# A change to a kernel

A Trainium2 kernel in raw Bass. Each change is traced through the code before it is run; then its result is given, and at the end why.

## The inputs

From the reference program:

~~~python
D_MODEL = 1024
BATCH = 1
SEQ = 512
DEPTH = 2
GRID_W = 64
CTX_LEN = 256
N_MIXERS = 4
F32 = jnp.float32
RMS_EPS = 1e-6
L2_EPS = 1e-6
ROPE_BASE = 10000.0
NA_HEADS = 16
NA_HEAD_DIM = D_MODEL // NA_HEADS
NA_WIN_ROWS = 8
NA_WIN_COLS = 16
GDN_HEADS = 8
GDN_HEAD_DIM = D_MODEL // GDN_HEADS
GDN_WIDTH = GDN_HEADS * GDN_HEAD_DIM
GDN_CONV = 3
GDN_CHUNK = 64
DIFF_HEADS = 8
DIFF_HEAD_DIM = D_MODEL // (2 * DIFF_HEADS)
DIFF_Q_BLOCK = 128
HY_ORDER = 2
HY_CONV = 3
HY_EMB_DIM = 33
HY_FILTER_WIDTH = 64
HY_MAX_DECAY = math.log(1e-2) / 0.3
HY_MIN_DECAY = math.log(1e-2) / 1.5
FFN_DIM = 2816
MOE_EXPERTS = 8
MOE_TOP_K = 2
MOE_FFN_DIM = 1408
kernel_name = 'hybrid_latent_diffusion_block'
~~~

The reference program's inputs, by name, type and shape:

~~~text
x: float32 [1, 512, 1024]
c: float32 [1, 1024]
ctx: float32 [1, 256, 1024]
c_ctx: float32 [1024]
ada_w: float32 [2, 1024, 6144]
ada_b: float32 [2, 6144]
norm_g: float32 [2, 2, 1024]
na_w_qkv: float32 [1024, 3072]
na_q_norm: float32 [64]
na_k_norm: float32 [64]
na_rpb: float32 [16, 15, 31]
na_w_o: float32 [1024, 1024]
gdn_w_qkv: float32 [1024, 3072]
gdn_conv: float32 [3, 3072]
gdn_w_gate: float32 [1024, 1024]
gdn_w_beta: float32 [2, 1024, 8]
gdn_w_decay: float32 [2, 1024, 8]
gdn_a_log: float32 [2, 8]
gdn_dt_bias: float32 [2, 8]
gdn_out_norm: float32 [128]
gdn_w_o: float32 [1024, 1024]
diff_w_qkv: float32 [1024, 3072]
diff_q_norm: float32 [64]
diff_k_norm: float32 [64]
diff_lambda: float32 [4, 64]
diff_out_norm: float32 [128]
diff_w_o: float32 [1024, 1024]
hy_w_in: float32 [1024, 3072]
hy_conv: float32 [3, 3072]
hy_filt_w1: float32 [33, 64]
hy_filt_b1: float32 [64]
hy_filt_freq: float32 [2, 64]
hy_filt_w2: float32 [64, 64]
hy_filt_b2: float32 [64]
hy_filt_w3: float32 [64, 4096]
hy_filt_b3: float32 [4096]
hy_skip: float32 [2, 1024]
hy_w_o: float32 [1024, 1024]
ffn_w_in: float32 [1, 1024, 5632]
ffn_w_out: float32 [1, 2816, 1024]
moe_router: float32 [1, 1024, 8]
moe_w_in: float32 [1, 8, 1024, 2816]
moe_w_out: float32 [1, 8, 1408, 1024]
~~~

## The kernel

This version passes the check below. Parts that the changes do not touch are left out, as marked.

~~~python
from contextlib import ExitStack
import numpy as np
import concourse.bass as bass
from concourse import mybir
F32 = mybir.dt.float32
U32 = mybir.dt.uint32
ALU = mybir.AluOpType
ACT = mybir.ActivationFunctionType
AX = mybir.AxisListType
P = 128
D = 1024
KD = D // P
CTX, LAT = 256, 512
TOK = CTX + LAT
GRID_R, GRID_C = 8, 64
BANK = 512
EPS = 1e-6
# ... lines 18 to 34 left out
GH, GD = 8, 128
CH = 64
C_IDENT = 0
C_MEAN = C_IDENT + P
C_HALF = C_MEAN + P
C_ONES = C_HALF + P
C_WMASK = C_ONES + P
C_CUMF = C_WMASK + 96
C_CUMB = C_CUMF + P
C_BLK = C_CUMB + P
# ... lines 45 to 97 left out
S_CONV = S_QN + 2
S_WBD = S_CONV + 72
# ... lines 100 to 139 left out
    m.ring = sb("weight_ring", SLOTS * SLOT)
    m.work = sb("work", 19500)
    m.const = sb("constants", C_ALL)
    m.small = sb("small_inputs", S_ALL)
# ... lines 144 to 149 left out
    m.H = m.ht[:, :].rearrange("p (k t) -> p k t", k=KD)
# ... lines 151 to 155 left out
def const(m, at, cols=P):
    return m.const[:, at:at + cols]
def semaphores(m, phase, names):
    return [m.ctx.enter_context(m.nc.semaphore(f"{phase}_{n}")) for n in names.split()]
# ... lines 160 to 166 left out
def load_and_modulation(m):
# ... lines 168 to 176 left out
    ident = const(m, C_IDENT)
# ... lines 178 to 334 left out
def neighbourhood_attention(m, ahead):
# ... lines 336 to 345 left out
    def area(cols):
        at[0] += cols
        assert at[0] <= 19500 - 2 * BIAS_RUN
        return cut(m, at[0] - cols, cols)
# ... lines 350 to 358 left out
    S = area(4 * BANK).rearrange("p (s h n) -> p s h n", s=2, h=2)
# ... lines 360 to 362 left out
    ident = const(m, C_IDENT)
# ... lines 364 to 369 left out
    BATCHES = ((0, 4), (4, 6))
    NORM = {3: 0, 5: 1}
    ADA_SLABS = 2
# ... lines 373 to 390 left out
    with nc.Block() as block:
        @block.sync
        def _(sp):
# ... lines 394 to 398 left out
            def body(i, u, pair, more):
# ... lines 400 to 405 left out
                for j in range(ADA_SLABS):
                    s, _, _, before = ada_steps[u * ADA_SLABS + j]
# ... lines 408 to 573 left out
        def _(act):
# ... lines 575 to 580 left out
            def take_root(batch, pair):
                t0, t1 = BATCHES[batch]
# ... lines 583 to 630 left out
        def _(dve):
# ... lines 632 to 638 left out
            def scale(batch, pair):
                t0, t1 = BATCHES[batch]
# ... lines 641 to 714 left out
def ring_steps(n_slabs, n_slots):
    steps = []
    for j in range(n_slabs):
        same = [x for x in range(n_slabs) if x % n_slots == j % n_slots]
        at = same.index(j)
        before = n_slabs + same[at - 1] + 1 if at else same[-1] + 1
# ... lines 721 to 729 left out
def project_to_residual(m, name, layer, first, load=None):
# ... lines 731 to 734 left out
    with nc.Block() as block:
# ... lines 736 to 740 left out
        def _(pe):
            for g in range(KD):
# ... lines 743 to 745 left out
                ws = slot(m, g // 4).rearrange("p (k n) -> p k n", k=KD)
# ... lines 747 to 911 left out
def experts(m):
# ... lines 913 to 929 left out
    def area(cols):
        at[0] += cols
        assert at[0] <= 19500
        return cut(m, at[0] - cols, cols)
# ... lines 934 to 948 left out
    small = area(4 * 4).rearrange("p (w t) -> p w t", w=4)
# ... lines 950 to 963 left out
    ident = const(m, C_IDENT)
    B = m.psum
# ... lines 966 to 980 left out
    with nc.Block() as block:
# ... lines 982 to 1177 left out
        def _(dve):
# ... lines 1179 to 1212 left out
            def of(c, r):
                return table[:, c, r * EXPERTS:(r + 1) * EXPERTS, :].rearrange("p e t -> p t e")
# ... lines 1215 to 1286 left out
class Steps:
# ... lines 1288 to 1292 left out
    def step(self, name):
        assert self.names[self.next] == name, (self.names[self.next], name)
        self.next = (self.next + 1) % len(self.names)
        return 1
    def after(self, head, name):
        return head * len(self.names) + len(self.names) + self.names.index(name) + 1
    def before(self, head, name):
        return head * len(self.names) + self.names.index(name) + 1
LEVELS = 6
PROBLEMS = 12
TILES = 6
# ... lines 1304 to 1313 left out
        sp.dma_start(W[:, s], wq[:, s, :, bass.ds(h * P, P)]).then_inc(m.gdn_w_in, 16)
def delta_net_ahead(m):
    m.gdn_w_in, = semaphores(m, "gdn", "w_in")
    return lambda sp: load_head_weights(m, sp, 0)
# ... lines 1318 to 1324 stand in the diff
            at[0] += cols
            return cut(m, at[0] - cols, cols)
        at[1] += cols
        assert at[1] <= SLOTS * SLOT
        return m.ring[:, at[1] - cols:at[1]]
# ... lines 1330 to 1335 left out
    sq_q, sq_o = area(LAT), area(LAT)
    o_sum, o_f = area(LAT), area(LAT)
    K, V = tiles(TILES), tiles(TILES)
    vb, kb, kd = tiles(PROBLEMS), tiles(PROBLEMS), tiles(PROBLEMS)
    EG, QE = tiles(8), tiles(8)
    S, DM = tiles(PROBLEMS, CH), tiles(PROBLEMS, CH)
    A, T, U, AM, Y = (tiles(PROBLEMS, CH) for _ in range(5))
    AT, qk = tiles(8, CH), tiles(8, CH)
    cu, wt = tiles(PROBLEMS), tiles(PROBLEMS)
    state = tiles(2)
    k_sq = tiles(TILES)
    G_, GC, BETA, BEG, EKD, CE = range(6)
    COEFS = 7
    coef = area(COEFS * GH * PROBLEMS).rearrange("p (c h n) -> p c h n", c=COEFS, h=GH)
# ... lines 1350 to 1360 stand in the diff
    small = m.small
    B = m.psum
    wg = dram["gdn_w_gate"].rearrange("(k p) n -> p k n", p=P)
    W = slot(m, 0).rearrange("p (s k n) -> p s k n", s=4, k=KD)
    conv_w = small[:, S_CONV:S_CONV + 72].rearrange("p (g h w) -> p g h w", g=3, h=GH)
    cum = (const(m, C_CUMF), const(m, C_CUMB))
    cum64 = (const(m, C_CUM64F, CH), const(m, C_CUM64B, CH))
    strict64 = (const(m, C_STRICTF, CH), const(m, C_STRICTB, CH))
    lev = (C_LEVF, C_LEVB)
    HALF_ROWS = (slice(0, CH), slice(CH, P))
    def blocks(b, n, at_=0):
        return B[b][:, at_:at_ + n * CH].rearrange("p (n t) -> p n t", n=n)
    def of(d):
        return slice(TILES * d, TILES * d + TILES)
    def spread(col, n, cols):
        return col.unsqueeze(2).broadcast_to([P, n, cols])
    def same(mask, n):
        return mask.unsqueeze(1).broadcast_to([P, n, CH])
    CONV = (("kc", uk[:, LAT:TOK], 3, 0, CTX, 1), ("vc", uv[:, LAT:TOK], 3, CTX, CTX, 2), ("k", uk[:, 0:LAT], 0, 0, LAT, 1),
            ("q", uq[:, 0:LAT], 1, 0, LAT, 0), ("v", uv[:, 0:LAT], 2, 0, LAT, 2))
# ... lines 1381 to 1393 stand in the diff
        pe_scan += [f"ws{s}.{d}" for d in range(2)] + (["gate"] if s == 10 else [])
        if s < 11:
            pe_scan += [f"kv{s}.{d}" for d in range(2)]
# ... lines 1397 to 1412 stand in the diff
        dve_scan += [f"vn{s}.{d}" for d in range(2)] + ([f"st{s}.{d}" for d in range(2)] if s < 11 else [])
    dve_scan += ["o", "arg_o", "inv_o", "normed", "out"]
    pool_names = ["S0", "S1", "dmk0", "dmk1", "kb0", "kb1", "am0.0", "am0.1", "am1.0", "am1.1", "am2.0", "am2.1", "qe0", "am3.0", "am3.1",
                  "qe1", "am4.0", "am4.1", "kd0", "am5.0", "am5.1", "kd1", "atm0", "atm1", "zero"]
    (pe_step, act_step, dve_step, pool_step, pe_scan_step, act_scan_step, dve_scan_step) = semaphores(
        m, "gdn", "pe_step act_step dve_step pool_step pe_scan_step act_scan_step dve_scan_step")
    TE, SC, VE, GP = Steps(pe_step, pe_names), Steps(act_step, act_names), Steps(dve_step, dve_names), Steps(pool_step, pool_names)
# ... lines 1420 to 1426 stand in the diff
        @block.sync
        def _(sp):
            def body(h, prep, scan):
                if prep and scan:
                    sp.wait_ge(pe_step, TE.before(h, "v"))
                    load_head_weights(m, sp, h)
                if scan:
                    sp.wait_ge(pe_scan_step, TS.before(h - 1, "gate"))
                    sp.dma_start(W[:, 3], wg[:, :, bass.ds((h - 1) * P, P)]).then_inc(gate_in, 16)
            turns(sp, body)
        @block.tensor
# ... lines 1438 to 1459 stand in the diff
                return mm
            def body(h, prep, scan):
                first = not scan
                def ws(s):
                    if not scan:
                        return
                    if s == 0:
                        pe.wait_ge(act_step, SC.before(h, "wt1b"))
                        pe.wait_ge(dve_step, VE.before(h, "cu1b"))
                        pe.wait_ge(pool_step, GP.before(h, "zero"))
                    for d in range(2):
                        _, t, half = scan_step(s, d)
                        c = HALF_ROWS[half]
                        if s:
                            pe.wait_ge(dve_scan_step, VS.before(h, f"st{s - 1}.{d}"))
                        nc.tensor.matmul(B[SCAN + d][c, 0:P], wt[:, TILES * d + t, c], state[:, d, :], start=True, stop=True)\
                            .then_inc(pe_scan_step, TS.step(f"ws{s}.{d}"))
                    if s >= 4:
                        if s == 4 and prep:
                            pe.wait_ge(act_step, SC.after(h, "eg1"))
                        for d in range(2):
                            _, t, half = scan_step(s, d)
                            o0 = t * P + CH * half
                            nc.tensor.matmul(B[OUT + d][:, o0:o0 + CH], state[:, d, :], QE[:, 4 * d + t, HALF_ROWS[half]],
                                             start=True, stop=False)
                def kv(s):
                    if not scan:
                        return
                    for d in range(2):
                        _, t, half = scan_step(s, d)
                        c = HALF_ROWS[half]
                        pe.wait_ge(dve_scan_step, VS.before(h, f"vn{s}.{d}"))
                        if s < 11:
                            nc.tensor.matmul(B[SCAN + d][:, P:2 * P], kd[c, TILES * d + t, :], cu[c, TILES * d + t, :], start=True, stop=True)\
                                .then_inc(pe_scan_step, TS.step(f"kv{s}.{d}"))
                    if s >= 4:
                        for d in range(2):
                            _, t, half = scan_step(s, d)
                            c = HALF_ROWS[half]
                            o0 = t * P + CH * half
                            nc.tensor.matmul(B[OUT + d][:, o0:o0 + CH], cu[c, TILES * d + t, :], AT[c, 4 * d + t, :], start=False, stop=True)\
                                .then_inc(pe_scan_step, TS.step(f"o{s}.{d}"))
                def gate_part(k0, k1):
                    if not scan:
                        return
# ... lines 1505 to 1511 stand in the diff
                def norm_sums():
                    if not scan:
                        return
                    pe.wait_ge(act_scan_step, SS.before(h, "sq_o"))
                    for t in range(4):
                        mm = nc.tensor.matmul(B[OUT][:, t:t + 1], sq_o[:, t * P:(t + 1) * P], const(m, C_ONES, 1), start=True, stop=True)
                    mm.then_inc(pe_scan_step, TS.step("ss_o"))
                def norm_rows():
                    if not scan:
                        return
                    pe.wait_ge(dve_scan_step, VS.before(h, "inv_o"))
# ... lines 1523 to 1526 left out
                if not prep:
                    for s in range(STEPS):
                        ws(s)
                        if 7 <= s < 11:
                            gate_part(2 * (s - 7), 2 * (s - 7) + 2)
                        kv(s)
                    norm_sums()
# ... lines 1534 to 1540 stand in the diff
                    mm.then_inc(pe_step, TE.step(name))
# ... lines 1542 to 1577 stand in the diff
                ws(4)
                project(1, 0, 0, CTX, TOK, 2, 4)
                kv(4)
                pe.wait_ge(act_step, SC.after(h, "silu_k"))
# ... lines 1582 to 1584 left out
                mm.then_inc(pe_step, TE.step("kt"))
                pe.wait_ge(dve_step, VE.after(h, "right_vc"))
                for t in range(6):
                    for half, c in enumerate(HALF_ROWS):
                        kt = uk[:, t * P + CH * half:t * P + CH * half + CH]
                        mm = nc.tensor.matmul(blocks(3, TILES)[c, t, :], kt, kt, start=True, stop=True)
                mm.then_inc(pe_step, TE.step("kk"))
# ... lines 1592 to 1594 left out
                project(1, 0, 0, CTX, TOK, 6, 8).then_inc(pe_step, TE.step("q"))
                ws(6)
                pe.wait_ge(act_step, SC.after(h, "Kc"))
                project(2, 0, 2, CTX, TOK, 0, 2)
                kv(6)
                project(2, 0, 2, CTX, TOK, 2, 4)
                ws(7)
                pe.wait_ge(act_step, SC.after(h, "K"))
                pe.wait_ge(dve_step, VE.after(h, "ad0"))
                turn(0, T, 0, "at0")
                pe.wait_ge(dve_step, VE.after(h, "ad1"))
# ... lines 1606 to 1612 stand in the diff
                        mm = nc.tensor.matmul(blocks(3, 4)[c, t, :], uk[:, tok], uq[:, tok], start=True, stop=True)
                mm.then_inc(pe_step, TE.step("qk"))
                project(2, 0, 2, CTX, TOK, 6, 8).then_inc(pe_step, TE.step("v"))
                ws(8)
                gate_part(0, 2)
                kv(8)
                for d in range(2):
                    pe.wait_ge(dve_step, VE.after(h, f"T0.{d}"))
# ... lines 1621 to 1624 left out
                pe.wait_ge(act_step, SC.after(h, "silu_v"))
                pe.wait_ge(act_step, SC.after(h, "U1"))
# ... lines 1627 to 1629 left out
                mm.then_inc(pe_step, TE.step("vt"))
# ... lines 1631 to 1633 left out
                kv(10)
                def level(l):
                    for d in range(2):
                        pe.wait_ge(pool_step, GP.after(h, f"am{l}.{d}"))
                        if l == 1:
# ... lines 1639 to 1645 stand in the diff
                                                      start=True, stop=True)
                        mm.then_inc(pe_step, TE.step(f"y{l}.{d}"))
                        if l == 1:
# ... lines 1649 to 1677 stand in the diff
                    for n in range(TILES):
                        for half, c in enumerate(HALF_ROWS):
                            b = (1, 0)[d] + 2 * half
                            mm = nc.tensor.matmul(blocks(b, TILES)[:, n, :], kb[c, TILES * d + n, :], U[c, TILES * d + n, :],
                                                  start=True, stop=True)
# ... lines 1683 to 1689 stand in the diff
                            mm = nc.tensor.matmul(B[b][c, at_:at_ + P], U[c, TILES * d + n, :], vb[c, TILES * d + n, :], start=True, stop=True)
                    mm.then_inc(pe_step, TE.step(f"cu{d}"))
            turns(pe, body)
        @block.scalar
# ... lines 1694 to 1709 stand in the diff
            nc.scalar.activation(coef[:, EKD], coef[:, EKD], ACT.Exp).then_inc(pre_act, 1)
            def body(h, prep, scan):
                def take_o():
                    if scan:
                        act.wait_ge(pe_scan_step, TS.before(h, "o11.1"))
                        nc.scalar.copy(o_f, B[OUT][:, :]).then_inc(act_scan_step, SS.step("o_f"))
                def square_o():
                    if scan:
                        act.wait_ge(dve_scan_step, VS.before(h, "o"))
                        nc.scalar.activation(sq_o, o_sum, ACT.Square).then_inc(act_scan_step, SS.step("sq_o"))
                def root_o():
                    if scan:
                        act.wait_ge(dve_scan_step, VS.before(h, "arg_o"))
                        nc.scalar.activation(rstd_o, rstd_o, ACT.Sqrt, bias=const(m, C_EPS + 3, 1), scale=1.0 / GD)\
                            .then_inc(act_scan_step, SS.step("root_o"))
                def take_gate():
                    if scan:
                        act.wait_ge(pe_scan_step, TS.before(h, "gate"))
                        act.wait_ge(dve_scan_step, VS.before(h - 1, "out"))
# ... lines 1729 to 1735 left out
                def tap(name):
                    _, dst, b, c0, n, g = CONV_OF[name]
                    act.wait_ge(pe_step, TE.after(h, {"kc": "kvc", "vc": "kvc"}.get(name, name)))
                    nc.scalar.activation(dst, B[b][:, c0:c0 + n], ACT.Identity, scale=cw[:, g, 1:2]).then_inc(act_step, SC.step(f"tap_{name}"))
                def silu(name):
                    dst = CONV_OF[name][1]
                    act.wait_ge(dve_step, VE.after(h, f"right_{name}"))
                    nc.scalar.activation(dst, dst, ACT.Silu).then_inc(act_step, SC.step(f"silu_{name}"))
# ... lines 1744 to 1749 stand in the diff
                    nc.scalar.activation(EG[:, 4 * d:4 * d + 4, :], B[OUT + d][:, :].rearrange("p (n t) -> p n t", n=4), ACT.Exp)\
                        .then_inc(act_step, SC.step(f"eg{d}"))
# ... lines 1752 to 1761 stand in the diff
                for t in range(4):
                    op = nc.scalar.activation(k_sq[:, t, :], B[0][:, t * P:(t + 1) * P], ACT.Square, accum_out=ss_k[:, t:t + 1])
                op.then_inc(act_step, SC.step("sq_k"))
                nc.scalar.copy(K[:, 0:4, :], B[0][:, :].rearrange("p (n t) -> p n t", n=4)).then_inc(act_step, SC.step("K"))
                for t in range(2):
                    op = nc.scalar.activation(k_sq[:, 4 + t, :], B[2][:, t * P:(t + 1) * P], ACT.Square, accum_out=ss_k[:, 4 + t:5 + t])
                op.then_inc(act_step, SC.step("sq_kc"))
                nc.scalar.copy(K[:, 4:6, :], B[2][:, 0:2 * P].rearrange("p (n t) -> p n t", n=2)).then_inc(act_step, SC.step("Kc"))
                act.wait_ge(act_step, SC.after(h, "sq_kc"))
                nc.scalar.activation(ss_k, ss_k, ACT.Sqrt, bias=const(m, C_EPS, 1)).then_inc(act_step, SC.step("root_k"))
                tap("q")
                silu("q")
                act.wait_ge(act_step, SC.after(h, "silu_q"))
                nc.scalar.activation(sq_q, uq, ACT.Square).then_inc(act_step, SC.step("sq_q"))
                tap("v")
                silu("v")
                for d in range(2):
                    act.wait_ge(pe_step, TE.after(h, f"tt{d}"))
                    nc.scalar.copy(U[:, of(d), :], blocks(d, TILES)).then_inc(act_step, SC.step(f"U{d}"))
                act.wait_ge(pe_step, TE.after(h, "vt"))
                nc.scalar.copy(V[:, 0:4, :], B[2][:, :].rearrange("p (n t) -> p n t", n=4)).then_inc(act_step, SC.step("V"))
                nc.scalar.copy(V[:, 4:6, :], B[1][:, 0:2 * P].rearrange("p (n t) -> p n t", n=2)).then_inc(act_step, SC.step("Vc"))
                take_gate()
                for l in range(1, LEVELS):
                    for d in range(2):
                        act.wait_ge(pe_step, TE.after(h, f"y{l}.{d}"))
                        nc.scalar.copy(Y[:, of(d), :], blocks(2 * d, TILES)).then_inc(act_step, SC.step(f"Y{l}.{d}"))
# ... lines 1789 to 1800 left out
        def _(pool):
            pool.sem_inc(pool_step, GP.credit)
            def body(h, prep, scan):
# ... lines 1804 to 1830 left out
                pool.wait_ge(act_step, SC.after(h, "Kc"))
# ... lines 1832 to 1836 left out
                pool.wait_ge(act_step, SC.after(h, "silu_q"))
                if scan:
                    pool.wait_ge(pe_scan_step, TS.before(h, "o11.1"))
# ... lines 1840 to 1849 left out
                for d in range(2):
                    pool.wait_ge(dve_step, VE.after(h, f"qk{d}"))
                    nc.gpsimd.tensor_tensor(AT[:, 4 * d:4 * d + 4, :], qk[:, 4 * d:4 * d + 4, :], same(cum64[d], 4), ALU.mult)\
                        .then_inc(pool_step, GP.step(f"atm{d}"))
                nc.gpsimd.memset(state, 0.0).then_inc(pool_step, GP.step("zero"))
            turns(pool, body)
        @block.vector
# ... lines 1857 to 1864 stand in the diff
            dve.wait_ge(pre_dve, 2)
            nc.vector.tensor_scalar(z3, z2, -1.0, None, ALU.mult).then_inc(pre_dve, 1)
            dve.wait_ge(pre_dve, 3)
            nc.vector.tensor_tensor(z3, z3, z2, ALU.min).then_inc(pre_dve, 1)
# ... lines 1869 to 1875 stand in the diff
            dve.wait_ge(pre_dve, 7)
            for d in range(2):
# ... lines 1878 to 1889 stand in the diff
                def vn(s):
                    if not scan:
                        return
                    for d in range(2):
                        _, t, half = scan_step(s, d)
                        c, n = HALF_ROWS[half], TILES * d + t
                        dve.wait_ge(pe_scan_step, TS.before(h, f"ws{s}.{d}"))
                        nc.vector.tensor_tensor(cu[c, n, :], cu[c, n, :], B[SCAN + d][c, 0:P], ALU.subtract)\
                            .then_inc(dve_scan_step, VS.step(f"vn{s}.{d}"))
                def st(s):
                    if not scan:
                        return
                    for d in range(2):
                        _, t, half = scan_step(s, d)
                        n = TILES * d + t
                        dve.wait_ge(pe_scan_step, TS.before(h, f"kv{s}.{d}"))
                        nc.vector.scalar_tensor_tensor(out=state[:, d, :], in0=state[:, d, :], scalar=chunk_eg[:, half, n:n + 1],
                                                       in1=B[SCAN + d][:, P:2 * P], op0=ALU.mult, op1=ALU.add)\
                            .then_inc(dve_scan_step, VS.step(f"st{s}.{d}"))
                def conv(name):
                    _, dst, b, c0, n, g = CONV_OF[name]
                    dve.wait_ge(act_step, SC.after(h, "tap_vc" if b == 3 else f"tap_{name}"))
                    nc.vector.scalar_tensor_tensor(out=dst[:, 1:n], in0=B[b][:, c0:c0 + n - 1], scalar=cw[:, g, 0:1], in1=dst[:, 1:n],
                                                   op0=ALU.mult, op1=ALU.add).then_inc(dve_step, VE.step(f"left_{name}"))
                    dve.wait_ge(dve_step, VE.after(h, f"left_{name}"))
                    nc.vector.scalar_tensor_tensor(out=dst[:, 0:n - 1], in0=B[b][:, c0 + 1:c0 + n], scalar=cw[:, g, 2:3], in1=dst[:, 0:n - 1],
                                                   op0=ALU.mult, op1=ALU.add).then_inc(dve_step, VE.step(f"right_{name}"))
                def value_rows(r):
                    n0 = 3 * r
                    t0 = n0 % TILES
                    dve.wait_ge(act_step, SC.after(h, "Vc"))
                    nc.vector.tensor_tensor(vb[:, n0:n0 + 3, :], V[:, t0:t0 + 3, :], spread(hc[:, BETA, n0:n0 + 3], 3, P), ALU.mult)\
                        .then_inc(dve_step, VE.step(f"vb{r}"))
                def sum_o():
                    if scan:
                        dve.wait_ge(act_scan_step, SS.before(h, "o_f"))
# ... lines 1926 to 1935 stand in the diff
                        nc.vector.reciprocal(rstd_o, rstd_o).then_inc(dve_scan_step, VS.step("inv_o"))
                def out_o():
                    if scan:
                        dve.wait_ge(pe_scan_step, TS.before(h, "bc_o"))
                        nc.vector.scalar_tensor_tensor(out=o_sum, in0=o_sum, scalar=small[:, S_ON:S_ON + 1], in1=B[OUT + 1][:, :],
                                                       op0=ALU.mult, op1=ALU.mult).then_inc(dve_scan_step, VS.step("normed"))
                        dve.wait_ge(dve_scan_step, VS.before(h, "normed"))
                        dve.wait_ge(act_scan_step, SS.before(h, "gate"))
                        nc.vector.tensor_tensor(m.O[:, bass.ds(h - 1, 1), :], o_sum.unsqueeze(1), gate.unsqueeze(1), ALU.mult)\
                            .then_inc(dve_scan_step, VS.step("out"))
# ... lines 1946 to 1955 left out
                dve.wait_ge(pool_step, GP.before(h, "kd1"))
                dve.wait_ge(dve_step, VE.before(h, "ce"))
                nc.vector.tensor_copy(hc.unsqueeze(2), coef[:, :, bass.ds(h, 1), :]).then_inc(dve_step, VE.step("head_coef"))
                nc.vector.tensor_copy(cw.unsqueeze(2), conv_w[:, :, bass.ds(h, 1), :]).then_inc(dve_step, VE.step("head_conv"))
                vn(0)
                st(0)
                dve.wait_ge(dve_step, VE.after(h, "head_conv"))
# ... lines 1963 to 1973 stand in the diff
                st(5)
                dve.wait_ge(act_step, SC.after(h, "root_k"))
                nc.vector.reciprocal(rk, ss_k).then_inc(dve_step, VE.step("rk"))
                dve.wait_ge(dve_step, VE.after(h, "rk"))
                nc.vector.tensor_tensor(hr.rearrange("p c (d t) -> p (c d) t", d=2), hc[:, BETA:EKD + 1].rearrange("p c (d t) -> p (c d) t", d=2),
# ... lines 1979 to 1982 left out
                for d in range(2):
                    dve.wait_ge(pe_step, TE.after(h, "kk"))
                    dve.wait_ge(pool_step, GP.after(h, f"dmk{d}"))
                    nc.vector.tensor_tensor(T[:, of(d), :], blocks(3, TILES), DM[:, of(d), :], ALU.mult).then_inc(dve_step, VE.step(f"ad{d}"))
                vn(7)
                for d in range(2):
                    dve.wait_ge(pe_step, TE.after(h, f"at{d}"))
                    nc.vector.tensor_tensor(A[:, of(d), :], blocks(d, TILES), spread(hr[:, 0, of(d)], TILES, CH), ALU.mult)\
                        .then_inc(dve_step, VE.step(f"a{d}"))
                st(7)
                for d in range(2):
# ... lines 1994 to 1999 stand in the diff
                        .then_inc(dve_step, VE.step(f"T0.{d}"))
                vn(8)
                conv("v")
                for s in range(8, 11):
                    st(s)
                    vn(s + 1)
# ... lines 2006 to 2016 stand in the diff
                value_rows(0)
                value_rows(1)
# ... lines 2019 to 2034 stand in the diff
                        nc.vector.tensor_copy(cu[:, TILES * d + n0:TILES * d + n1, :],
                                              B[b][:, 0:(n1 - n0) * P].rearrange("p (n t) -> p n t", n=n1 - n0))\
                            .then_inc(dve_step, VE.step(f"cu{d}{'ab'[half]}"))
            turns(dve, body)
    for engine in (TE, SC, VE, GP, TS, SS, VS):
# ... lines 2040 to 2073 left out
~~~

## The check

Each version is built for the chip and then run in the instruction-level simulator with its race detector on. The run must end, and the outputs must be finite and agree with the reference within bounds. A version can fail by a data race, a semaphore race, a deadlock, NaN or inf, wrong values, a read of memory that it has not written, or a refusal by the build. The simulator fills memory that was never written with NaN and refuses most reads of bytes that still belong to an earlier tile.

## Change 1, to the kernel above

~~~diff
--- before.py
+++ after.py
@@ -1318,7 +1318,7 @@
 def delta_net(m):
     nc, dram = m.nc, m.dram
     w_in = m.gdn_w_in
-    gate_in, pre_pe, pre_act, pre_dve, quads_go = semaphores(m, "gdn", "gate_in pre_pe pre_act pre_dve quads_go")
+    gate_in, pre_pe, pre_act, pre_dve = semaphores(m, "gdn", "gate_in pre_pe pre_act pre_dve")
     at = [0, SLOT]
     def area(cols):
         if at[0] + cols <= 19500:
@@ -1350,11 +1350,12 @@
     hc = area(COEFS * PROBLEMS).rearrange("p (c n) -> p c n", c=COEFS)
     hr = area(3 * PROBLEMS).rearrange("p (c n) -> p c n", c=3)
     cw = area(9).rearrange("p (g w) -> p g w", g=3)
+    zt = area(TOK)
     z = area(6 * 32).rearrange("p (t n) -> p t n", t=6)
     z2, z3 = (area(6 * 16).rearrange("p (t n) -> p t n", t=6) for _ in range(2))
     ea = area(16)
     ss_k, rk = area(TILES), area(TILES)
-    qn, rstd_o = area(4), area(4)
+    qn, qn_kept, rstd_o = area(4), area(4), area(4)
     chunk_eg = area(2 * PROBLEMS).rearrange("p (c n) -> p c n", c=2)
     ident = const(m, C_IDENT)
     ident64 = const(m, C_ID64, CH)
@@ -1381,13 +1382,11 @@
     CONV_OF = {c[0]: c for c in CONV}
     SCAN, OUT = 4, 6
     STEPS = 12
-    pe_names = ["kvc", "eg", "dm0", "dm1", "k", "kt", "kk", "q", "at0", "at1", "qk", "v", "tt0", "tt1", "vt"]
+    pe_names = ["kvc", "k", "eg", "dm0", "dm1", "kt", "kk", "q", "at0", "at1", "qk", "v", "tt0", "tt1", "vt"]
     for l in range(1, LEVELS):
         pe_names += [f"y{l}.{d}" for d in range(2)]
         for d in range(2):
-            pe_names += ([f"t{l}.{d}"] if l < LEVELS - 1 else []) + [f"u{l}.{d}"]
-        if l == 2:
-            pe_names += ["ssq"]
+            pe_names += [f"u{l}.{d}"] + ([f"t{l}.{d}"] if l < LEVELS - 1 else [])
     pe_names += ["wt0", "wt1", "cu0", "cu1"]
     pe_scan = []
     for s in range(STEPS):
@@ -1397,16 +1396,16 @@
         if s >= 4:
             pe_scan += [f"o{s}.{d}" for d in range(2)]
     pe_scan += ["ss_o", "bc_o"]
-    act_names = (["tap_kc", "tap_vc", "eg0", "eg1", "dm0", "dm1", "silu_kc", "silu_vc", "tap_k", "silu_k", "sq_k", "K", "sq_kc", "Kc",
+    act_names = (["tap_kc", "tap_vc", "tap_k", "eg0", "eg1", "dm0", "dm1", "silu_kc", "silu_vc", "silu_k", "sq_k", "K", "sq_kc", "Kc",
                   "root_k", "tap_q", "silu_q", "sq_q", "tap_v", "silu_v", "U0", "U1", "V", "Vc"]
                  + [f"Y{l}.{d}" for l in range(1, LEVELS) for d in range(2)] + ["wt0a", "wt0b", "wt1a", "wt1b"])
     act_scan = ["gate", "o_f", "sq_o", "root_o"]
     dve_names = ["head_coef", "head_conv", "left_kc", "right_kc", "left_vc", "right_vc", "left_k", "right_k", "rk", "hr", "left_q", "right_q",
-                 "ad0", "ad1", "a0", "a1", "qk0", "qk1", "T0.0", "T0.1", "left_v", "right_v"]
+                 "ad0", "ad1", "a0", "a1", "qk0", "qk1", "qn", "T0.0", "T0.1", "left_v", "right_v"]
     for l in range(1, LEVELS):
         for d in range(2):
-            dve_names += ([f"T{l}.{d}"] if l < LEVELS - 1 else []) + [f"U{l}.{d}"]
-        dve_names += {1: [], 2: ["vb0", "vb1"], 3: ["vb2", "qn"], 4: ["vb3"], 5: ["ce"]}[l]
+            dve_names += [f"U{l}.{d}"] + ([f"T{l}.{d}"] if l < LEVELS - 1 else [])
+        dve_names += {1: [], 2: ["vb0", "vb1"], 3: ["vb2"], 4: ["vb3"], 5: ["ce", "qn_kept"]}[l]
     dve_names += ["cu0a", "cu0b", "cu1a", "cu1b"]
     dve_scan = []
     for s in range(STEPS):
@@ -1420,7 +1419,7 @@
     TS, SS, VS = Steps(pe_scan_step, pe_scan), Steps(act_scan_step, act_scan), Steps(dve_scan_step, dve_scan)
     def turns(eng, body):
         body(0, True, False)
-        with eng.Fori(1, GH) as h:
+        for h in range(1, GH):
             body(h, True, True)
         body(GH, False, True)
     with nc.Block() as block:
@@ -1438,22 +1437,26 @@
         def _(pe):
             pe.sem_inc(pe_step, TE.credit)
             pe.sem_inc(pe_scan_step, TS.credit)
-            for t in range(6):
-                t0 = CTX + t * P if t < 4 else (t - 4) * P
-                for k in range(KD):
-                    mm = nc.tensor.matmul(B[0][:, 32 * t:32 * t + 32], m.H[:, k, t0:t0 + P], small[:, S_WBD + 32 * k:S_WBD + 32 * k + 32],
-                                          start=(k == 0), stop=(k == KD - 1))
+            for k in range(KD):
+                wbd = small[:, S_WBD + 32 * k:S_WBD + 32 * k + 32]
+                nc.tensor.matmul(B[4][0:32, :], wbd, m.H[:, k, CTX:TOK], start=(k == 0), stop=(k == KD - 1))
+                mm = nc.tensor.matmul(B[5][0:32, 0:CTX], wbd, m.H[:, k, 0:CTX], start=(k == 0), stop=(k == KD - 1))
             mm.then_inc(pre_pe, 1)
-            pe.wait_ge(pre_dve, 11)
+            def gates_turned():
+                pe.wait_ge(pre_act, 2)
+                for t in range(6):
+                    mm = nc.tensor.transpose(B[6][:, 32 * t:32 * t + 32], zt[0:32, t * P:(t + 1) * P], ident[0:32, 0:32])
+                mm.then_inc(pre_pe, 1)
             def heads(b):
                 return B[b][:, 0:GH * PROBLEMS].rearrange("p (h n) -> p h n", h=GH)
-            for d in range(2):
-                nc.tensor.matmul(heads(1)[:, :, of(d)], cum[d], coef[:, G_, :, of(d)], start=True, stop=True)
-            nc.tensor.matmul(heads(2), const(m, C_BLK), coef[:, G_], start=True, stop=True)
-            for c in range(2):
-                mm = nc.tensor.matmul(heads(3 + c), const(m, C_BLK + CH * c, 1).to_broadcast([P, P]), coef[:, G_], start=True, stop=True)
-            mm.then_inc(pre_pe, 1)
-            pe.wait_ge(pre_act, 8)
+            def decay_sums():
+                pe.wait_ge(pre_dve, 11)
+                for d in range(2):
+                    nc.tensor.matmul(heads(4)[:, :, of(d)], cum[d], coef[:, G_, :, of(d)], start=True, stop=True)
+                nc.tensor.matmul(heads(5), const(m, C_BLK), coef[:, G_], start=True, stop=True)
+                for c in range(2):
+                    mm = nc.tensor.matmul(heads(6 + c), const(m, C_BLK + CH * c, 1).to_broadcast([P, P]), coef[:, G_], start=True, stop=True)
+                mm.then_inc(pre_pe, 1)
             def project(b, c0, s, t0, t1, k0=0, k1=KD):
                 for k in range(k0, k1):
                     mm = nc.tensor.matmul(B[b][:, c0:c0 + t1 - t0], W[:, s, k, :], m.H[:, k, t0:t1], start=(k == 0), stop=(k == KD - 1))
@@ -1505,7 +1508,7 @@
                     if k0 == 0:
                         pe.wait_ge(gate_in, h * 16)
                         if prep:
-                            pe.wait_ge(dve_step, VE.after(h, "qk1"))
+                            pe.wait_ge(dve_step, VE.after(h, "qn"))
                     mm = project(3, 0, 3, CTX, TOK, k0, k1)
                     if k1 == KD:
                         mm.then_inc(pe_scan_step, TS.step("gate"))
@@ -1534,7 +1537,6 @@
                     norm_rows()
                     return
                 def turn(b, X, d, name):
-                    pe.sem_inc(quads_go, 1)
                     for n in range(TILES):
                         for c in HALF_ROWS:
                             mm = nc.tensor.matmul(blocks(b, TILES)[c, n, :], X[c, TILES * d + n, :], ident64[c, :], start=True, stop=True)
@@ -1542,36 +1544,40 @@
                 pe.wait_ge(dve_step, VE.before(h, "cu0b"))
                 pe.wait_ge(w_in, h * 48 + 48)
                 project(3, 0, 1, 0, CTX)
+                if h == 0:
+                    gates_turned()
                 ws(0)
                 project(3, CTX, 2, 0, CTX).then_inc(pe_step, TE.step("kvc"))
                 kv(0)
+                pe.wait_ge(dve_step, VE.before(h, "cu1b"))
+                project(0, 0, 1, CTX, TOK, 0, 2)
+                ws(1)
+                project(0, 0, 1, CTX, TOK, 2, 4)
+                if h == 0:
+                    decay_sums()
+                kv(1)
+                project(0, 0, 1, CTX, TOK, 4, 6)
+                ws(2)
+                project(0, 0, 1, CTX, TOK, 6, 8).then_inc(pe_step, TE.step("k"))
+                kv(2)
                 pe.wait_ge(dve_step, VE.after(h, "head_coef"))
-                if not isinstance(h, int):
+                if h:
                     pe.wait_ge(dve_scan_step, VS.before(h - 1, "normed"))
+                else:
+                    pe.wait_ge(pre_act, 10)
                 for d in range(2):
                     for t in range(4):
                         n = TILES * d + t
                         mm = nc.tensor.matmul(B[OUT + d][:, t * P:(t + 1) * P], hc[:, G_, n:n + 1].to_broadcast([P, P]), cum[d],
                                               start=True, stop=True)
                 mm.then_inc(pe_step, TE.step("eg"))
-                ws(1)
-                pe.wait_ge(dve_step, VE.before(h, "cu1b"))
+                ws(3)
                 for d in range(2):
                     pe.wait_ge(pool_step, GP.after(h, f"S{d}"))
-                    pe.sem_inc(quads_go, 1)
                     for n in range(TILES):
                         for c in HALF_ROWS:
-                            mm = nc.tensor.matmul(blocks(d, TILES)[c, n, :], S[c, TILES * d + n, :], cum64[d][c, :], start=True, stop=True)
+                            mm = nc.tensor.matmul(blocks(2 - d, TILES)[c, n, :], S[c, TILES * d + n, :], cum64[d][c, :], start=True, stop=True)
                     mm.then_inc(pe_step, TE.step(f"dm{d}"))
-                kv(1)
-                pe.wait_ge(act_step, SC.after(h, "dm0"))
-                project(0, 0, 1, CTX, TOK, 0, 2)
-                ws(2)
-                project(0, 0, 1, CTX, TOK, 2, 4)
-                kv(2)
-                project(0, 0, 1, CTX, TOK, 4, 6)
-                ws(3)
-                project(0, 0, 1, CTX, TOK, 6, 8).then_inc(pe_step, TE.step("k"))
                 kv(3)
                 pe.wait_ge(act_step, SC.after(h, "dm1"))
                 project(1, 0, 0, CTX, TOK, 0, 2)
@@ -1606,7 +1612,9 @@
                 turn(1, T, 1, "at1")
                 project(2, 0, 2, CTX, TOK, 4, 6)
                 kv(7)
-                pe.wait_ge(act_step, SC.after(h, "silu_q"))
+                pe.wait_ge(act_step, SC.after(h, "sq_q"))
+                for t in range(4):
+                    nc.tensor.matmul(B[3][:, CTX + t:CTX + t + 1], sq_q[:, t * P:(t + 1) * P], const(m, C_ONES, 1), start=True, stop=True)
                 for t in range(4):
                     for half, c in enumerate(HALF_ROWS):
                         tok = slice(t * P + CH * half, t * P + CH * half + CH)
@@ -1639,7 +1647,6 @@
                             pe.wait_ge(act_step, SC.after(h, ("U1", "Vc")[d]))
                         else:
                             pe.wait_ge(dve_step, VE.after(h, f"U{l - 1}.{d}"))
-                        pe.sem_inc(quads_go, 1)
                         for n in range(TILES):
                             for c in HALF_ROWS:
                                 mm = nc.tensor.matmul(blocks(2 * d, TILES)[c, n, :], AM[c, TILES * d + n, :], U[c, TILES * d + n, :],
@@ -1649,29 +1656,23 @@
                             ws(11) if d == 0 else kv(11)
                     for d in range(2):
                         pe.wait_ge(act_step, SC.after(h, f"Y{l}.{d}"))
+                        for n in range(TILES):
+                            for c in HALF_ROWS:
+                                mm = nc.tensor.matmul(blocks(2 * d, TILES)[c, n, :], T[c, TILES * d + n, :], Y[c, TILES * d + n, :],
+                                                      start=True, stop=True)
+                        mm.then_inc(pe_step, TE.step(f"u{l}.{d}"))
                         if l == 1 and d == 1 and scan:
                             pe.wait_ge(act_scan_step, SS.before(h, "gate"))
-                        pe.sem_inc(quads_go, 1)
                         if l < LEVELS - 1:
                             for n in range(TILES):
                                 for c in HALF_ROWS:
                                     mm = nc.tensor.matmul(blocks(2 * d + 1, TILES)[c, n, :], Y[c, TILES * d + n, :], T[c, TILES * d + n, :],
                                                           start=True, stop=True)
                             mm.then_inc(pe_step, TE.step(f"t{l}.{d}"))
-                        for n in range(TILES):
-                            for c in HALF_ROWS:
-                                mm = nc.tensor.matmul(blocks(2 * d, TILES)[c, n, :], T[c, TILES * d + n, :], Y[c, TILES * d + n, :],
-                                                      start=True, stop=True)
-                        mm.then_inc(pe_step, TE.step(f"u{l}.{d}"))
                 for l in range(1, LEVELS):
                     level(l)
                     if l == 2:
                         norm_sums()
-                        pe.wait_ge(act_step, SC.after(h, "sq_q"))
-                        for t in range(4):
-                            mm = nc.tensor.matmul(B[OUT][:, 4 + t:5 + t], sq_q[:, t * P:(t + 1) * P], const(m, C_ONES, 1),
-                                                  start=True, stop=True)
-                        mm.then_inc(pe_step, TE.step("ssq"))
                 norm_rows()
                 for d in range(2):
                     pe.wait_ge(dve_step, VE.after(h, f"U{LEVELS - 1}.{d}"))
@@ -1683,7 +1684,6 @@
                     mm.then_inc(pe_step, TE.step(f"wt{d}"))
                 for d in range(2):
                     pe.wait_ge(act_step, SC.after(h, f"wt{d}b"))
-                    pe.sem_inc(quads_go, 1)
                     for n in range(TILES):
                         b, at_ = ((1, 0)[d], n * P) if n < 4 else ((3, 2)[d], (n - 4) * P)
                         for c in HALF_ROWS:
@@ -1694,16 +1694,19 @@
         def _(act):
             act.sem_inc(act_step, SC.credit)
             act.sem_inc(act_scan_step, SS.credit)
+            act.wait_ge(pre_pe, 1)
+            nc.scalar.copy(zt[0:32, 0:LAT], B[4][0:32, :]).then_inc(pre_act, 1)
+            nc.scalar.copy(zt[0:32, LAT:TOK], B[5][0:32, 0:CTX]).then_inc(pre_act, 1)
             act.wait_ge(pre_dve, 1)
             nc.scalar.activation(z[:, :, 0:16], z[:, :, 0:16], ACT.Sigmoid).then_inc(pre_act, 1)
             nc.scalar.activation(ea, small[:, S_ALOG:S_ALOG + 16], ACT.Exp).then_inc(pre_act, 1)
             act.wait_ge(pre_dve, 4)
             nc.scalar.activation(z3, z3, ACT.Exp).then_inc(pre_act, 1)
-            act.wait_ge(pre_act, 3)
+            act.wait_ge(pre_act, 5)
             nc.scalar.activation(z3, z3, ACT.Ln, bias=const(m, C_EPS + 2, 1)).then_inc(pre_act, 1)
-            act.wait_ge(pre_pe, 2)
+            act.wait_ge(pre_pe, 3)
             for c in range(2):
-                nc.scalar.activation(coef[:, CE + c], B[3 + c][:, 0:GH * PROBLEMS].rearrange("p (h n) -> p h n", h=GH), ACT.Exp)\
+                nc.scalar.activation(coef[:, CE + c], B[6 + c][:, 0:GH * PROBLEMS].rearrange("p (h n) -> p h n", h=GH), ACT.Exp)\
                     .then_inc(pre_act, 1)
             act.wait_ge(pre_dve, 13)
             nc.scalar.activation(coef[:, BEG], coef[:, GC], ACT.Exp).then_inc(pre_act, 1)
@@ -1744,6 +1747,7 @@
                 act.wait_ge(dve_step, VE.after(h, "head_conv"))
                 tap("kc")
                 tap("vc")
+                tap("k")
                 act.wait_ge(pe_step, TE.after(h, "eg"))
                 act.wait_ge(pool_step, GP.before(h, "qe1"))
                 for d in range(2):
@@ -1752,10 +1756,9 @@
                 act.wait_ge(dve_step, VE.before(h, "qk1"))
                 for d in range(2):
                     act.wait_ge(pe_step, TE.after(h, f"dm{d}"))
-                    nc.scalar.activation(DM[:, of(d), :], blocks(d, TILES), ACT.Exp).then_inc(act_step, SC.step(f"dm{d}"))
+                    nc.scalar.activation(DM[:, of(d), :], blocks(2 - d, TILES), ACT.Exp).then_inc(act_step, SC.step(f"dm{d}"))
                 silu("kc")
                 silu("vc")
-                tap("k")
                 silu("k")
                 act.wait_ge(pe_step, TE.after(h, "kt"))
                 act.wait_ge(pool_step, GP.before(h, "kd1"))
@@ -1857,8 +1860,8 @@
         def _(dve):
             dve.sem_inc(dve_step, VE.credit)
             dve.sem_inc(dve_scan_step, VS.credit)
-            dve.wait_ge(pre_pe, 1)
-            nc.vector.tensor_copy(z, B[0][:, 0:192].rearrange("p (t n) -> p t n", t=6)).then_inc(pre_dve, 1)
+            dve.wait_ge(pre_pe, 2)
+            nc.vector.tensor_copy(z, B[6][:, 0:192].rearrange("p (t n) -> p t n", t=6)).then_inc(pre_dve, 1)
             dve.wait_ge(pre_dve, 1)
             dtb = small[:, S_DTB:S_DTB + 16].unsqueeze(1).broadcast_to([P, 6, 16])
             nc.vector.tensor_tensor(z2, z[:, :, 16:32], dtb, ALU.add).then_inc(pre_dve, 1)
@@ -1869,7 +1872,7 @@
             dve.wait_ge(pre_dve, 4)
             nc.vector.tensor_scalar(z2, z2, 0.0, None, ALU.max).then_inc(pre_dve, 1)
             dve.wait_ge(pre_dve, 5)
-            dve.wait_ge(pre_act, 4)
+            dve.wait_ge(pre_act, 6)
             nc.vector.tensor_tensor(z2, z2, z3, ALU.add).then_inc(pre_dve, 1)
             dve.wait_ge(pre_dve, 6)
             nc.vector.tensor_tensor(z2, z2, ea.unsqueeze(1).broadcast_to([P, 6, 16]), ALU.mult).then_inc(pre_dve, 1)
@@ -1878,12 +1881,12 @@
                 for c, src, f in ((G_, z2, -1.0), (BETA, z, 1.0)):
                     nc.vector.tensor_scalar(coef[:, c, :, of(d)], src[:, :, GH * d:GH * d + GH].rearrange("p t h -> p h t"),
                                             f, None, ALU.mult).then_inc(pre_dve, 1)
-            dve.wait_ge(pre_pe, 2)
-            nc.vector.tensor_copy(coef[:, GC], B[1][:, 0:GH * PROBLEMS].rearrange("p (h n) -> p h n", h=GH)).then_inc(pre_dve, 1)
+            dve.wait_ge(pre_pe, 3)
+            nc.vector.tensor_copy(coef[:, GC], B[4][:, 0:GH * PROBLEMS].rearrange("p (h n) -> p h n", h=GH)).then_inc(pre_dve, 1)
             dve.wait_ge(pre_dve, 12)
-            nc.vector.tensor_tensor(coef[:, EKD], B[2][:, 0:GH * PROBLEMS].rearrange("p (h n) -> p h n", h=GH), coef[:, GC],
+            nc.vector.tensor_tensor(coef[:, EKD], B[5][:, 0:GH * PROBLEMS].rearrange("p (h n) -> p h n", h=GH), coef[:, GC],
                                     ALU.subtract).then_inc(pre_dve, 1)
-            dve.wait_ge(pre_act, 8)
+            dve.wait_ge(pre_act, 10)
             nc.vector.tensor_tensor(coef[:, BEG], coef[:, BEG], coef[:, BETA], ALU.mult).then_inc(pre_dve, 1)
             dve.wait_ge(pre_dve, 14)
             def body(h, prep, scan):
@@ -1926,10 +1929,8 @@
                         nc.vector.tensor_tensor(o_sum, o_f, B[OUT + 1][:, :], ALU.add).then_inc(dve_scan_step, VS.step("o"))
                 def arg_o():
                     if scan:
-                        if prep:
-                            dve.wait_ge(pe_step, TE.after(h, "ssq"))
                         dve.wait_ge(pe_scan_step, TS.before(h, "ss_o"))
-                        nc.vector.tensor_tensor(rstd_o, qn, B[OUT][:, 0:4], ALU.add).then_inc(dve_scan_step, VS.step("arg_o"))
+                        nc.vector.tensor_tensor(rstd_o, qn_kept, B[OUT][:, 0:4], ALU.add).then_inc(dve_scan_step, VS.step("arg_o"))
                 def inv_o():
                     if scan:
                         dve.wait_ge(act_scan_step, SS.before(h, "root_o"))
@@ -1963,11 +1964,12 @@
                 conv("kc")
                 vn(1)
                 conv("vc")
-                for s in range(1, 4):
-                    st(s)
-                    if s < 3:
-                        vn(s + 1)
+                st(1)
+                vn(2)
+                st(2)
+                vn(3)
                 conv("k")
+                st(3)
                 vn(4)
                 st(4)
                 vn(5)
@@ -1994,6 +1996,8 @@
                     dve.wait_ge(pe_step, TE.after(h, "qk"))
                     nc.vector.tensor_tensor(qk[:, 4 * d:4 * d + 4, :], blocks(3, 4), DM[:, TILES * d:TILES * d + 4, :], ALU.mult)\
                         .then_inc(dve_step, VE.step(f"qk{d}"))
+                dve.wait_ge(dve_step, VE.before(h, "qn_kept"))
+                nc.vector.tensor_scalar(qn, B[3][:, CTX:CTX + 4], float(GD * GD * EPS), None, ALU.mult).then_inc(dve_step, VE.step("qn"))
                 for d in range(2):
                     dve.wait_ge(pool_step, GP.after(h, f"am0.{d}"))
                     nc.vector.tensor_tensor(T[:, of(d), :], same(ident64, TILES), AM[:, of(d), :], ALU.subtract)\
@@ -2006,11 +2010,12 @@
                 def level(l):
                     for d in range(2):
                         dve.wait_ge(pe_step, TE.after(h, f"u{l}.{d}"))
+                        nc.vector.tensor_tensor(U[:, of(d), :], U[:, of(d), :], blocks(2 * d, TILES), ALU.subtract)\
+                            .then_inc(dve_step, VE.step(f"U{l}.{d}"))
                         if l < LEVELS - 1:
+                            dve.wait_ge(pe_step, TE.after(h, f"t{l}.{d}"))
                             nc.vector.tensor_tensor(T[:, of(d), :], T[:, of(d), :], blocks(2 * d + 1, TILES), ALU.subtract)\
                                 .then_inc(dve_step, VE.step(f"T{l}.{d}"))
-                        nc.vector.tensor_tensor(U[:, of(d), :], U[:, of(d), :], blocks(2 * d, TILES), ALU.subtract)\
-                            .then_inc(dve_step, VE.step(f"U{l}.{d}"))
                 level(1)
                 sum_o()
                 level(2)
@@ -2019,16 +2024,16 @@
                 level(3)
                 value_rows(2)
                 arg_o()
-                dve.wait_ge(pe_step, TE.after(h, "ssq"))
-                if scan:
-                    dve.wait_ge(dve_scan_step, VS.before(h, "arg_o"))
-                nc.vector.tensor_scalar(qn, B[OUT][:, 4:8], float(GD * GD * EPS), None, ALU.mult).then_inc(dve_step, VE.step("qn"))
                 level(4)
                 value_rows(3)
                 inv_o()
                 level(5)
                 out_o()
                 nc.vector.tensor_copy(chunk_eg, hc[:, CE:CE + 2]).then_inc(dve_step, VE.step("ce"))
+                dve.wait_ge(dve_step, VE.after(h, "qn"))
+                if scan:
+                    dve.wait_ge(dve_scan_step, VS.before(h, "arg_o"))
+                nc.vector.tensor_copy(qn_kept, qn).then_inc(dve_step, VE.step("qn_kept"))
                 for d in range(2):
                     dve.wait_ge(pe_step, TE.after(h, f"cu{d}"))
                     for half, (b, n0, n1) in enumerate((((1, 0)[d], 0, 4), ((3, 2)[d], 4, 6))):
~~~

### Trace

1. Hunks in order.
 - `quads_go` leaves the semaphore list.
 - `zt = area(TOK)` and `qn_kept` are added.
 - `pe_names`, `act_names` and `dve_names` are reordered: `k`/`tap_k` move early, `u` goes before `t`, `U` before `T`, `ssq` is dropped, `qn` moves and `qn_kept` is new.
 - `Fori` becomes a Python `range`.
 - The gate projection is transposed through B[4], B[5], `zt` and B[6]. Decay sums move to B[4] to B[7].
 - The gate part waits on `qn`.
 - The PE head is reordered: `k` in B[0], then `eg`, then `dm` in B[2] and B[1].
 - The squared sum of q moves into B[3] columns 256 to 259.
 - In `level`, the PE issues `u` before `t`.
 - ACT has two `zt` copies first, so its `pre_act` counts rise by 2.
 - DVE has its preamble banks, the scan order, `qn`/`qn_kept`, and `U` before `T`.

2. Preamble counts. `pre_pe` is 1 after the projection, 2 after `gates_turned`, 3 after `decay_sums`. `pre_act`: copies 1 and 2, Sigmoid 3, `ea` 4, Exp 5, Ln 6, the two CE 7 and 8, BEG 9, and the remaining Exp on EKD 10. The waits 5, 6 and 10 match. The DVE z copy waits `pre_pe` 2, and `pre_dve` still runs 1 to 14.

3. Are the preamble operands written and legal? `B[4][0:32, :]` is [32, 512], exactly one bank, and `B[5][0:32, 0:CTX]` is a separate bank, so the interleaved groups do not share a zero region. The increment sits on the last B[5] matmul; the Trainium skill's TensorE page says matmuls complete in program order, so B[4] is finished too. `zt` columns 0 to 511 hold latents and 512 to 767 context, and tiles t = 0..3 and 4..5 read them in that order, as the old loop did. All six transposes fill B[6] columns 0 to 191, which is what z reads.

4. Reuse of those banks. `decay_sums` waits `pre_dve` 11, which follows the z read of B[6] and, through `pre_act`, the reads of B[4] and B[5]. `eg` at h = 0 waits `pre_act` 10, beyond the CE reads of B[6] and B[7]. The DVE reads of B[4] and B[5] are long past when body 1 starts `ws(0)`, which needs `cu1b`. This part is ordered.

5. Does the preamble deadlock? PE reaches `gates_turned` needing only ACT's copies and reaches `decay_sums` needing only DVE up to 11, whose inputs are `pre_pe` 2 and `pre_act` 6. ACT's Ln comes before its `pre_pe` 3 wait. There is no cycle.

6. Head and scan order, body 1.
 - PE: `ws(0)`, kvc, `kv(0)`, k 0-2, `ws(1)`, k 2-4, `kv(1)`, k 4-6, `ws(2)`, k 6-8, `kv(2)`, eg, `ws(3)`, dm, `kv(3)`.
 - DVE: vn0, st0, conv kc, vn1, conv vc, st1, vn2, st2, vn3, conv k, st3.
 - ACT: tap_kc, tap_vc, tap_k, eg, dm.
 `kv(1)` needs vn1, which needs conv kc, which needs `tap_vc`; that precedes ACT's wait for `k`. `ws(4)` needs st3, behind conv k, behind `tap_k`, which needs only `k`. No cycle appears. The names agree with the issue order.

7. Banks in the head. B[0] is now written after `VE.before(h, "cu1b")`, the last DVE cu read. `dm0` in B[2] is read by ACT before `silu_k`, which PE awaits ahead of `kt`. `dm1` in B[1] is released by the `dm1` wait before `project(1, ...)`. These close.

8. The `qn` move. The squared sums use B[3] columns 256 to 259. The earlier `kk` in B[3] was consumed by `ad0` and `ad1`, both awaited before `turn(1, T, 1, "at1")`. `qk` covers columns 0 to 255, and its increment comes after the sums. The gate projection, which takes all of B[3], waits `qn`. In-place life of `qn`: its write waits `VE.before(h, "qn_kept")`. `qn_kept` waits `qn` and `arg_o`.

9. Can `arg_o` read `qn_kept` unordered, particularly in body 8, which has no prep? `arg_o` waits `ss_o`; PE issued that after `ws(0)`, which waited `cu1b`. `cu1b` counts past `qn_kept` on the same semaphore. The path through PE orders it.

10. `Fori` unrolled: `if h:` equals the old non-integer test for h = 1..7, and `VS.before(0, "normed")` is met by the credit. Step counters wrap per head. Nothing breaks.

11. `quads_go`: no printed line waits on it, so its removal loses no wait. As a sequencer increment it did not order matmul completions.

12. Space: `zt` and `qn_kept` add 772 columns. SLOTS and SLOT are not printed, so the total cannot be formed.

13. Levels. New DVE order per level: U{l}.0, T{l}.0, U{l}.1, T{l}.1. `U{l}.d` waits `u{l}.d`; `T{l}.d` waits `t{l}.d`. The PE at the next level waits `pe.wait_ge(dve_step, VE.after(h, f"U{l - 1}.{d}"))`. Before, `T` stood ahead of `U`, so that wait covered T as well. What now covers `T{l-1}.d`?

14. Level 2 by hand, body 0 with no scan. `y2.0` waits U1.0. `y2.1` waits U1.1, which counts past T1.0 but stops one short of T1.1. Then PE waits `Y2.0` and `Y2.1`, ACT copies that wait only for `y2.0` and `y2.1`. `u2.0` reads T[of(0)], covered by T1.0. `u2.1` reads `T[c, TILES * 1 + n, :]`, which DVE's `T1.1` writes. No printed wait includes T1.1. Next `t2.1` reads the same T and writes `blocks(3, TILES)`, bank 3, which `T1.1` reads.

15. Could other waits close it? `GP.after(h, f"am{l}.{d}")` is a pool wait; what the pool awaits before rewriting AM lies in left-out lines 1804 to 1849. AM's own previous readers at l = 2 are `y1.d`, not T1. The ACT lines 1789 to 1800 are also left out, but any scan wait there is absent in body 0, where `scan` is False. On the printed lines, T1.1 and `u2.1` are unordered, and so are T1.1 and `t2.1` on bank 3. The same repeats at levels 3 and 4; at level 5 `u5.1` reads T4.1 likewise.

16. Would timing save it? DVE normally finishes T1.1 while `y2.1` and the ACT copy run, so values would probably be right. A detector that follows semaphores still has no edge. The PSUM page's rule is to guard by bank × quadrant; bank 3 has no such guard here.

17. The last use: `wt` writes banks 1 and 3 after U5.1, which stands after T4.1 in DVE's count. That end closes.

18. Weighing: preamble, head, `qn` and names hold. The reordered levels leave T for d = 1 without a wait on PE, on every head. The forecast is a data race between DVE's `T1.1` and the PE's `u2.1`/`t2.1`; the remaining doubt is an unseen pool wait on T.

Verdict before the run: it fails with a data race (chance of passing: 27 in 100).

### Result

The version failed with a data race.

~~~text
RaceCondition: Single-core race (core 0)
READ(weight_ring) without proper synchronization with prior op WRITE(weight_ring) which is DVE instruction #1525, but this READ is only synchronized with DVE instructions through #1524.
Prior Instruction I-11860 : DVE TensorTensor wait:S[gdn_pe_step]>=68 out=[dt.float32@weight_ring_set+4480:[[16384, 128], [1, 384]]] in=[dt.float32@weight_ring_set+4480:[[16384, 128], [1, 384]], dt.float32@bank3_set:[[512, 128], [1, 384]]] op=AluOpType.subtract  update:S[gdn_dve_step]++1
Current Instruction I-5061 :  PE Matmult wait:S[gdn_act_step]>=66 out=[dt.float32@bank2_set:[[512, 64], [1, 64]]] in=[dt.float32@weight_ring_set+6784:[[16384, 64], [1, 64]], dt.float32@weight_ring_set+4480:[[16384, 64], [1, 64]]] start_tensor_calc=True stop_tensor_calc=True tile_size=(64, 64) tile_position=(0, 0) 
~~~

## Trying a fix

Steps 14 and 15 found this. DVE #1525, waiting `gdn_pe_step` 68 for `t1.1`, is `T1.1`, writing 4480 from bank 3; the PE Matmult into bank 2, waiting `gdn_act_step` 66 for `Y2.1`, is `u2.1`. The PE's synchronization stops at 1524.

~~~diff
--- before.py
+++ after.py
@@ -1657,4 +1657,6 @@
                     for d in range(2):
                         pe.wait_ge(act_step, SC.after(h, f"Y{l}.{d}"))
+                        if l > 1:
+                            pe.wait_ge(dve_step, VE.after(h, f"T{l - 1}.{d}"))
                         for n in range(TILES):
                             for c in HALF_ROWS:
~~~

Each `u{l}.d` from level 2 on now follows the DVE write of its T, and `t{l}.d` follows the read of its bank; level 1 has the printed wait for `T0.d`. `T{l - 1}.d` needs only the earlier `t{l - 1}.d` and earlier DVE work, so no cycle is seen. No counts or space change. The doubt is a second race hidden in left-out pool lines or in the unrolled heads. Chance of passing: 86 in 100.

The patched version passed the check.

The pass confirms the added waits, which cure the fault: `T{l - 1}.{d}` now comes before both `u{l}.{d}` and `t{l}.{d}`. For d = 0 the wait is redundant, since PE already waited for `U{l - 1}.1`, so only d = 1 gains an order. The DVE order, `y` ahead of T, and the rest of the change stay. No other printed place needs mending; the patched version was not run on a chip.

## Why change 1 failed

The deciding rule comes from the message and from the overview page of the Trainium skill: engines run in parallel, and only semaphores order them. Before the change T stood ahead of U in DVE's order, so the one wait on `U{l - 1}.{d}` covered both.

The wait on `Y2.1` adds nothing, because `Y2.1` follows `y2.1`, whose wait on DVE is again U1.1.

On a chip the missing edge permits a stale T or a PSUM collision on bank 3; whether timing hides it is not run.

The trace in hindsight. The forecast was right, with the reported pair: step 14 decided it, naming `T1.1` against `u2.1` in body 0.

Step 17 is false in "`wt` writes banks 1 and 3 after U5.1": `(1, 0)[d] + 2 * half` gives banks 1 and 3 to wt0, which waits U5.0; wt1 takes 0 and 2. U5.0 also follows T4.1, so its conclusion holds.

Step 15 left the pool and ACT lines open; the message shows they supplied no edge for this pair. Its second pair, `t2.1` writing bank 3, is not named by the message; in the patched version the new wait stands before it. Step 16's guess about timing is not run. Step 12's space doubt is settled: the version built.

To carry over. When two instructions on one engine swap order, list every wait on the one that now comes first and check whether it had also been covering the other's result for another engine.
